# A change to a kernel

A Trainium2 kernel in raw Bass. Each change is traced through the code before it is run; then its result is given, and at the end why.

## The inputs

From the reference program:

~~~python
D_MODEL = 1024
BATCH = 1
SEQ = 128
DEPTH = 1
DEC_BATCH = 1
DEC_SEQ = 1024
PAST_LEN = 256
GRID_W = 64
MIX_WIDTH = D_MODEL
POOL_WIDTH = MIX_WIDTH // 4
POOL_WINDOWS = (2, 4, 8, 16)
N_POOL_GROUPS = len(POOL_WINDOWS)
POOL_GROUP = POOL_WIDTH // N_POOL_GROUPS
NA_WIDTH = MIX_WIDTH // 2
NA_HEAD_DIM = 64
NA_HEADS = NA_WIDTH // NA_HEAD_DIM
NA_ROWS = 8
NA_COLS = 16
Q_BLOCK = 128
DN_WIDTH = MIX_WIDTH - POOL_WIDTH - NA_WIDTH
DN_HEAD_DIM = 64
DN_HEADS = DN_WIDTH // DN_HEAD_DIM
DN_CONV = 4
DN_CHUNK = 64
N_EXPERTS = 16
N_EXPERT_GROUPS = 4
EXPERTS_PER_GROUP = N_EXPERTS // N_EXPERT_GROUPS
TOP_K = 2
D_EXPERT = 512
IN_SIZES = (POOL_WIDTH, NA_WIDTH, NA_WIDTH, NA_WIDTH, 3 * DN_WIDTH, DN_WIDTH, 2 * DN_HEADS, 2 * DN_HEADS)
IN_WIDTH = sum(IN_SIZES)
EPS = 1e-6
F32 = jnp.float32
kernel_name = 'hybrid_pool_natten_deltanet_moe_diffusion_step'
~~~

The reference program's inputs, by name, type and shape:

~~~text
x_prompt: float32 [1, 128, 1024]
x_sample: float32 [1, 1024, 1024]
cache_na_k: float32 [1, 1, 8, 256, 64]
cache_na_v: float32 [1, 1, 8, 256, 64]
state_dn: float32 [1, 1, 2, 4, 64, 64]
c: float32 [1, 1024]
c_ctx: float32 [1024]
norm1_g: float32 [1, 1024]
norm2_g: float32 [1, 1024]
w_ada: float32 [1, 1024, 6144]
b_ada: float32 [1, 6144]
w_in: float32 [1, 1024, 2832]
w_out: float32 [1, 1024, 1024]
w_pool: float32 [1, 4, 64, 64]
pool_scale: float32 [1, 256]
q_norm_g: float32 [1, 64]
k_norm_g: float32 [1, 64]
rpb: float32 [1, 8, 15, 31]
dn_conv_w: float32 [1, 4, 768]
dn_a_log: float32 [1, 2, 4]
dn_dt_bias: float32 [1, 2, 4]
dn_norm_g: float32 [1, 64]
w_router: float32 [1024, 16]
b_router: float32 [16]
w_gate: float32 [1, 16, 1024, 512]
w_up: float32 [1, 16, 1024, 512]
w_down: float32 [1, 16, 512, 1024]
~~~

## The kernel

This version passes the check below. Parts that the changes do not touch are left out, as marked.

~~~python
import concourse.bass as bass
from concourse import mybir
F32 = mybir.dt.float32
U32 = mybir.dt.uint32
F32R = mybir.dt.float32r
ALU = mybir.AluOpType
ACT = mybir.ActivationFunctionType
AX = mybir.AxisListType
P = 128
D = 1024
KD = D // P
CTX, LAT = 128, 1024
N_TOK = CTX + LAT
NT = N_TOK // P
POOL_W, NA_W, DN_W = 256, 512, 256
HEAD = 64
NA_H, DN_H = NA_W // HEAD, DN_W // HEAD
# ... lines 18 to 21 left out
EPS = 1e-6
NEG = -1e30
GRID = 64
RPB_W = 31
RPB_REP = 66
RPB_ROW = RPB_REP * RPB_W
# ... lines 28 to 30 left out
POOL_ROW = POOL_LAT + LAT + POOL_PAD
# ... lines 32 to 34 left out
CAP = 256
UNITS = 6
UNIT_X, UNIT_H = 7, 6
OVER = (2 * N_TOK - 2 * CAP) // P
# ... lines 39 to 44 left out
COL_Z = COL_DN + 3 * DN_W
ADA_EARLY = 2 * D // 512
# ... lines 47 to 58 stand in the diff
GROUPS = [(COL_Z, DN_W + 4 * DN_H, "zba", 0, 37880, 40056),
          (COL_DN, 256, "dn", 0, 30824, 32872),
# ... lines 61 to 71 left out
def load_projection(sp, s, d, g):
    col, width = GROUPS[g][:2]
    src = d["w_in"][0].rearrange("(k p) n -> p k n", p=P)[:, :, col:col + width]
    sp.dma_start(s.w_whole[g], src).then_inc(s.w_loaded[g], 16)
class Store:
    pass
def views(nc, s):
# ... lines 79 to 96 left out
        v = nc.alloc_sbuf_tensor_at(name, [P, n], dtype, offset=base + 4 * at)[:, :]
        return v.rearrange("p (a b) -> p a b", a=shape[0]) if len(shape) == 2 else v
# ... lines 99 to 104 stand in the diff
    s.level = [view(CST["level"][0] + 192 * b, 3, HEAD) for b in range(6)]
    s.colmask, s.before, s.ones = cst("colmask"), cst("before"), cst("ones")
    s.grid16, s.token, s.over_id = cst("grid16"), cst("token"), cst("over_id")
    at = CST_W
    s.mod_a1 = view(at, KD, 2); at += 16
    s.mod_b1 = view(at, KD, 2); at += 16
    s.gain1 = view(at, KD); at += 8
    s.epsc = view(at, 1); at += 1
    s.ss = view(at, NT); at += NT
    s.rstd = view(at, NT); at += NT
    s.qgain = view(at, 1); at += 1
    s.kgain = view(at, 1); at += 1
# ... lines 117 to 128 stand in the diff
    s.pool_fm = view(12288, 2, POOL_ROW)
    s.qkv_fm = view(14656, 6, CONV_ROW)
# ... lines 131 to 135 left out
    for g, (_, width, _, _, x_at, high_at) in enumerate(GROUPS):
        s.w_whole.append(parts(f"w_whole{g}", x_at, KD, width, dtype=F32))
# ... lines 138 to 145 stand in the diff
    s.kcT = view(47092, 4, PAST)
    s.vc_tm = view(48116, 2, NA_W)
    s.kc_tm = view(49140, 2, NA_W)
    s.sq_ring = [view(50164 + 512 * i, 512) for i in range(2)]
    s.qk_ss = view(51188, 2 * NT * NA_H)
    s.qk_r = view(51332, 2 * NT * NA_H)
# ... lines 152 to 155 left out
    s.bias = [view(21604 + 896 * i, 14, GRID) for i in range(4)]
# ... lines 157 to 163 left out
    at = 26248
# ... lines 165 to 178 left out
    at = 37876
# ... lines 180 to 209 left out
    at = 52000
# ... lines 211 to 216 left out
    at = 27648
# ... lines 218 to 244 left out
    s.further_idx = view(41984, 1).bitcast(U32)
    s.g2_row = view(12288, 2, D)
# ... lines 247 to 393 stand in the diff
    for g, (_, width, kind, first, _, _) in enumerate(GROUPS):
        if kind in ("dn", "pool"):
# ... lines 396 to 413 left out
        c = (i - first) // 6
        return c if i >= first and (i - first) % 6 == 0 and c < 6 else None
# ... lines 416 to 440 stand in the diff
        @block.scalar
        def _(act):
            def split(g):
                act.wait_ge(s.w_loaded[g], 16)
# ... lines 445 to 457 stand in the diff
                if conv_row(i - 1) is not None:
# ... lines 459 to 476 stand in the diff
                c = conv_row(i)
                if c is None:
                    continue
                if c == 0:
                    dve.wait_ge(taps_in, 64)
                    dve.wait_ge(padded, 3)
                    dve.wait_ge(act_out, LAST_DN // 2 + 1)
                    dve.wait_ge(dve_out, (LAST_DN + 1) // 2)
                if c >= 1:
                    dve.wait_ge(conv_silu, c)
                u, out = s.qkv_fm[:, c], s.conv
                nc.vector.tensor_scalar(out, u[:, 0:NJ], s.taps[:, c, 0:1], None, ALU.mult).then_inc(conv_chain, 1)
                for k in range(1, 4):
                    dve.wait_ge(conv_chain, 3 * c + k)
                    nc.vector.scalar_tensor_tensor(out, u[:, k:k + NJ], s.taps[:, c, k:k + 1], out, ALU.mult,
# ... lines 492 to 500 stand in the diff
                for k in range(KD):
                    for n_pass, (a, b) in enumerate(((0, 0), (0, 1), (1, 0))):
                        first, last = (k, n_pass) == (0, 0), (k, n_pass) == (KD - 1, 2)
                        if wc:
                            mm = nc.tensor.matmul(out_of(i), w[a][:, k, wc[0]:wc[0] + wc[1]], h[b][t0 // THIRD][:, k, :], start=first, stop=last)
# ... lines 506 to 511 stand in the diff
    squared, summed, std_done, r_done = sem("qk_squared"), sem("qk_summed"), sem("qk_std_done"), sem("qk_r_done")
    scaled, turned, out = sem("qk_scaled"), sem("qk_turned"), sem("qk_out")
# ... lines 514 to 516 left out
    with nc.Block() as block:
        @block.sync
        def _(sp):
# ... lines 520 to 525 left out
            sp.dma_start(s.kgain_row, d["k_norm_g"].to_broadcast([P, HEAD])).then_inc(gain_in, 16)
            sp.wait_ge(kn_done, 1)
            sp.dma_start(d["out_k"][0, 0].rearrange("h p d -> p h d"),
                         s.kn_ctx.rearrange("p (h d) -> p h d", h=NA_H)).then_inc(kn_stored, 16)
            sp.wait_ge(kn_stored, 16)
        @block.scalar
        def _(act):
            for j, (t, w) in enumerate(tiles):
                if j >= 2:
                    act.wait_ge(summed, j - 1)
                nc.scalar.activation(s.sq_ring[j % 2], tm[w][:, t, :], ACT.Square).then_inc(squared, 1)
            act.wait_ge(summed, len(tiles))
            nc.scalar.activation(s.qk_r, s.qk_ss, ACT.Sqrt, bias=s.epsc, scale=1.0 / HEAD).then_inc(std_done, 1)
            for i in range(2):
                act.wait_ge(kc_turned, i + 1)
                nc.scalar.copy(s.kcT[:, :, i * P:(i + 1) * P], s.bank[4 + i].rearrange("p (a b) -> p a b", a=4)).then_inc(kc_out, 1)
            for j, (t, w) in enumerate(tiles):
                act.wait_ge(turned, j + 1)
                dst = (s.qT, s.kT)[w][:, :, t * P:(t + 1) * P]
                nc.scalar.activation(dst, s.bank[j % 4].rearrange("p (a b) -> p a b", a=4), ACT.Copy,
                                     scale=(s.qgain, s.kgain)[w]).then_inc(out, 1)
        @block.vector
        def _(dve):
            for j, (t, w) in enumerate(tiles):
                dve.wait_ge(squared, j + 1)
                nc.vector.tensor_reduce(s.qk_ss[:, j * NA_H:(j + 1) * NA_H],
                                        s.sq_ring[j % 2].rearrange("p (h d) -> p h d", h=NA_H), AX.X, ALU.add).then_inc(summed, 1)
            dve.wait_ge(std_done, 1)
            nc.vector.reciprocal(s.qk_r, s.qk_r).then_inc(r_done, 1)
# ... lines 555 to 565 left out
        def _(pe):
            pe.wait_ge(cache_in, 64)
            for i in range(2):
                for hp in range(4):
                    tr = nc.tensor.transpose(s.bank[4 + i][:, hp * P:(hp + 1) * P], s.kc_tm[:, i, hp * P:(hp + 1) * P], s.ident)
                tr.then_inc(kc_turned, 1)
            for j, (t, w) in enumerate(tiles):
# ... lines 573 to 575 left out
                for hp in range(4):
                    tr = nc.tensor.transpose(s.bank[j % 4][:, hp * P:(hp + 1) * P], tm[w][:, t, hp * P:(hp + 1) * P], s.ident)
# ... lines 578 to 580 left out
    rows, kh = LAT // GRID, 8
# ... lines 582 to 587 left out
def stage_attention(nc, s, d):
    sem = s.sem
    bias_in, bias_ready = [sem(f"bias_in{i}") for i in range(4)], sem("bias_ready")
    scored, neg_max, weighted = sem("at_scored"), sem("at_neg_max"), sem("at_weighted")
    turned, act_out, dve_out = sem("at_turned"), sem("at_act_out"), sem("at_dve_out")
    part_max, zero_set, rows_zeroed = sem("at_part_max"), sem("zero_rows_set"), sem("rows_zeroed")
    inverse, mixed, mixed_read, chain = [sem("at_" + n) for n in ("inverse", "mixed", "mixed_read", "chain")]
# ... lines 595 to 606 left out
        t, r0, n, _ = tiles[q]
# ... lines 608 to 618 left out
        at = 2 * (j % 4) + par
        return v[:, at:at + 1]
    with nc.Block() as block:
# ... lines 622 to 627 stand in the diff
                    sp.wait_ge(bias_ready, h - 3)
                for a in range(2):
                    src = bass.AP(tensor=d["rpb_rows"].tensor, offset=(h * 15 + 1 - a) * RPB_ROW + 15,
                                  ap=[[RPB_W - 1, GRID], [RPB_ROW, 14], [1, GRID]])
                    sp.dma_start(s.bias[h % 4][a * GRID:(a + 1) * GRID], src).then_inc(bias_in[h % 4], 16)
        @block.gpsimd
        def _(pool):
            nc.gpsimd.memset(s.zero_rows, 0.0).then_inc(zero_set, 1)
            def masked_bias(h):
                b, m = s.bias[h % 4], s.bias_mid[h % 4]
                pool.wait_ge(bias_in[h % 4], 32 * (h // 4 + 1))
                nc.gpsimd.tensor_tensor(b, s.colmask.unsqueeze(1).to_broadcast([P, 14, GRID]), b, ALU.subtract).then_inc(chain, 1)
                pool.wait_ge(chain, 3 * h + 1)
                nc.gpsimd.tensor_copy(m, b[:, 2:11, :]).then_inc(chain, 1)
                pool.wait_ge(chain, 3 * h + 2)
                nc.gpsimd.memset(m[0:GRID, 8, :], -NEG)
                nc.gpsimd.memset(m[GRID:P, 0, :], -NEG).then_inc(chain, 1)
                pool.wait_ge(chain, 3 * h + 3)
# ... lines 646 to 657 left out
        def _(act):
            def turned_out(j, par):
                n = min(len(blocks(pairs[j][1])), 4) * P
                act.wait_ge(turned, 2 * j + 2 - par)
                nc.scalar.copy(s.wT[par][:, 0:n], flipped(par)[:, 0:n]).then_inc(act_out, 1)
            def weigh(j, par):
                act.wait_ge(neg_max, 2 * j + par + 1)
                w = weights(j, par)[:, 0:width(pairs[j][1])]
                nc.scalar.activation(w, w, ACT.Exp, scale=-1.0, bias=column(s.at_nm, j, par),
                                     accum_out=column(s.at_sum, j, par)).then_inc(weighted, 1)
# ... lines 668 to 676 left out
        def _(dve):
# ... lines 678 to 694 left out
            def biased_max(j, par):
# ... lines 696 to 708 left out
                else:
                    bias = s.bias_mid[h % 4] if n == 9 else s.bias[h % 4][:, m0:m0 + n, :]
# ... lines 711 to 716 left out
                    nc.vector.tensor_scalar(w[:, 0:PAST], scores(par)[:, 0:PAST], 1.0, m1, ALU.mult, ALU.min,
                                            accum_out=nm).then_inc(neg_max, 1)
# ... lines 719 to 762 left out
            def turn(j, par):
                for b, (col, n, _, _) in enumerate(blocks(pairs[j][1])):
                    tr = nc.tensor.transpose(flipped(par)[0:n, b * P:(b + 1) * P], weights(j, par)[:, col:col + n], s.ident)
                tr.then_inc(turned, 1)
# ... lines 767 to 799 left out
LATE = list(range(ADA_EARLY, 5 * D // 512))
def load_late(sp, s, d, i):
    src = d["w_ada"][0].rearrange("(k p) n -> p k n", p=P)[:, :, LATE[i] * 512:(LATE[i] + 1) * 512]
# ... lines 803 to 807 left out
    rows_done, rows_ready = s.sem("late_rows_done"), s.sem("late_rows_ready")
    sem = s.sem
    small_in, chain = sem("dn_small_in"), sem("dn_chain")
    k_turned, v_turned, k_out, v_out = sem("dn_k_turned"), sem("dn_v_turned"), sem("dn_k_out"), sem("dn_v_out")
    q_squared, k_squared, q_summed, k_summed = sem("dn_q_squared"), sem("dn_k_squared"), sem("dn_q_summed"), sem("dn_k_summed")
    std_done, r_done, r_spread, k_scaled = sem("dn_std"), sem("dn_r"), sem("dn_r_spread"), sem("dn_k_scaled")
    sig_done, abs_done, exp_done, ln_done, g_done = [sem("dn_" + n) for n in ("sig", "abs", "exp", "ln", "g")]
# ... lines 815 to 991 left out
    sem = s.sem
    both = lambda name: [sem(f"{name}_{x}") for x in "ab"]
# ... lines 994 to 1011 left out
    def place(n, r):
        return order(n).index(r)
# ... lines 1014 to 1490 left out
    sem = s.sem
    wp_in, mapped, pool_out = sem("w_pool_in"), sem("pool_mapped"), sem("pool_out")
    gain_in, squared, summed, std_done, chain, z_turned, z_done = [sem("fin_" + n) for n in ("gain", "sq", "sum", "std", "chain", "z_turned", "z")]
    finished, turned, dn_out = sem("dn_finished"), sem("mix_turned"), sem("mix_out")
    w_in, g_in, x_in = [sem(f"w_out_in{i}") for i in range(2)], sem("g1_in"), [sem(f"xr_in{i}") for i in range(2)]
    product, gated, added = sem("out_product"), sem("out_gated"), sem("out_added")
    rows_in, n2_squared, n2_std, n2_rstd, a_done, h_half, h_ready = [sem("n2_" + n) for n in ("in", "sq", "std", "rstd", "a", "half", "ready")]
# ... lines 1498 to 1573 left out
            def turn(t):
                if t >= 1:
                    pe.wait_ge(dn_out, t)
                for p in range(2):
                    for c in range(2):
                        cols = slice((2 * p + c) * HEAD, (2 * p + c + 1) * HEAD)
                        for rows in sides:
                            mm = nc.tensor.matmul(s.bank[4][rows, cols], s.o_dn[rows, t, cols], s.ident64[rows, :], start=True, stop=True)
                mm.then_inc(turned, 1)
# ... lines 1583 to 1703 left out
def stage_route(nc, s, d):
    sem = s.sem
    b_in, sig_done, chain, mask_ready, counted = [sem("rt_" + n) for n in ("bias", "sig", "chain", "mask", "counted")]
    slots_ready, scattered, read_back = sem("slots_ready"), sem("slots_scattered"), sem("slots_read")
    g2_in, b_in2, g2_done, g2_ready, g2_stored = sem("g2_ada_in"), sem("g2_bias_in"), sem("g2_done"), sem("g2_ready"), sem("g2_stored")
    R = s.route
# ... lines 1710 to 1728 left out
        def _(act):
            nc.scalar.activation(R["score"], s.bank[7][:, 0:NT * N_EXP], ACT.Sigmoid).then_inc(sig_done, 1)
        @block.gpsimd
        def _(pool):
            pool.wait_ge(slots_ready, 1)
            for t in range(NT):
                for which in (s.slot_hi, s.slot_lo):
                    nc.gpsimd.indirect_dma_start(out=d["slot_token"], out_offset=bass.IndirectOffsetOnAxis(ap=which[:, t:t + 1], axis=0),
                                                 in_=s.token_id[:, t:t + 1], in_offset=None).then_inc(scattered, 16)
            pool.wait_ge(scattered, 16 * 2 * NT)
        @block.tensor
        def _(pe):
            pe.wait_ge(mask_ready, 1)
            nc.tensor.matmul(s.bank[5][:, 0:NT * N_EXP], s.before, R["mask"], start=True, stop=True)
            nc.tensor.matmul(s.bank[6][:, 0:NT * N_EXP], s.ones, R["mask"], start=True, stop=True).then_inc(counted, 1)
            pe.wait_ge(g2_in, 32)
            for i in range(2):
                for k in range(KD):
                    mm = nc.tensor.matmul(s.bank[i][0:2, :], s.silu[:, k, :], s.g2_ring[i][:, k, :], start=(k == 0), stop=(k == KD - 1))
            mm.then_inc(g2_done, 1)
# ... lines 1749 to 1834 left out
    src = d[kind][0, e].rearrange("(k p) n -> p k n", p=P)
# ... lines 1836 to 1838 left out
    src = unit_source(d, j)
    sp.dma_start(s.unit_x[j % UNIT_X].rearrange("p (k n) -> p k n", n=src.shape[2]), src).then_inc(s.unit_in[j % UNIT_X], 16)
def stage_experts(nc, s, d):
    sem = s.sem
    high_done, low_done, first_half = sem("unit_high"), sem("unit_low"), sem("first_half")
    gathered, turned, rows_high, rows_low = sem("gathered"), sem("hg_turned"), sem("rows_high"), sem("rows_low")
    gate_up, silu_done, hid_done = sem("gate_up"), sem("hid_silu"), sem("hid_done")
# ... lines 1846 to 1863 left out
        def _(sp):
            for j in range(UNIT_X, N_UNITS):
                multiplied(sp, j - UNIT_X)
                load_unit(sp, s, d, j)
        @block.gpsimd
        def _(pool):
            for e in range(N_EXP):
                if e >= 1:
                    pool.wait_ge(turned, 2 * e)
                for i in range(2):
                    nc.gpsimd.indirect_dma_start(out=s.hg_rows[:, i, :], out_offset=None, in_=d["h2_rows"],
                                                 in_offset=bass.IndirectOffsetOnAxis(ap=s.slot_idx[:, 2 * e + i:2 * e + i + 1], axis=0)
                                                 ).then_inc(gathered, 16)
        @block.scalar
        def _(act):
            def split(j):
                if j >= N_UNITS:
                    return
                act.wait_ge(s.unit_in[j % UNIT_X], 16 * (j // UNIT_X + 1))
                if j >= UNIT_H:
                    multiplied(act, j - UNIT_H)
                nc.scalar.copy(s.unit_high[j % UNIT_H], s.unit_x[j % UNIT_X]).then_inc(high_done, 1)
# ... lines 1886 to 1926 left out
            def split(j):
                if j >= N_UNITS:
                    return
                dve.wait_ge(high_done, j + 1)
                nc.vector.tensor_tensor(s.unit_low[j % UNIT_X], s.unit_x[j % UNIT_X], s.unit_high[j % UNIT_H].bitcast(F32), ALU.subtract).then_inc(low_done, 1)
# ... lines 1932 to 1973 left out
            def turn(e):
                pe.wait_ge(gathered, 32 * (e + 1))
                for i in range(2):
                    if e >= 2:
                        pe.wait_ge(y_act, 2 * (e - 2) + i + 1)
                        pe.wait_ge(y_dve, 2 * (e - 2) + i + 1)
                    for k in range(KD):
                        tr = nc.tensor.transpose(s.bank[2 * i + k // 4][:, (k % 4) * P:(k % 4 + 1) * P],
                                                 s.hg_rows[:, i, k * P:(k + 1) * P], s.ident)
                    tr.then_inc(turned, 1)
# ... lines 1984 to 2027 left out
def stage_further(nc, s, d):
# ... lines 2029 to 2033 left out
    sem = s.sem
    idx_in, w_in, rows_in, turned, out = sem("fu_idx"), sem("fu_w"), sem("fu_rows"), sem("fu_turned"), sem("fu_out")
    gate_up, silu_done, hid_ready, down, y_ready, stored = [sem("fu_" + n) for n in ("gate_up", "silu", "hid", "down", "y", "stored")]
    counted = [idx_in, w_in, turned, out, gate_up, silu_done, hid_ready, down, y_ready, stored]
    with nc.If(n_over > 0):
        with nc.Fori(0, OVER) as o:
            with nc.Block() as block:
                @block.sync
                def _(sp):
# ... lines 2043 to 2045 left out
                    for j, kind in enumerate(kinds):
                        src = d[kind][0].rearrange("e (k p) n -> p (e k) n", p=P)
# ... lines 2048 to 2053 left out
                def _(pool):
                    pool.wait_ge(idx_in, 16)
                    nc.gpsimd.indirect_dma_start(out=s.hg[0][:, 0, :], out_offset=None, in_=d["h2_rows"],
                                                 in_offset=bass.IndirectOffsetOnAxis(ap=s.further_idx, axis=0)).then_inc(rows_in, 16)
                    pool.wait_ge(rows_in, o * 16 + 16)
                @block.tensor
                def _(pe):
                    pe.wait_ge(rows_in, o * 16 + 16)
                    for k in range(KD):
                        tr = nc.tensor.transpose(s.bank[k // 4][:, (k % 4) * P:(k % 4 + 1) * P], s.hg[0][:, 0, k * P:(k + 1) * P], s.ident)
# ... lines 2064 to 2079 left out
                def _(act):
                    act.wait_ge(turned, 1)
                    for half in range(2):
                        nc.scalar.copy(s.hgT[0][:, 4 * half:4 * half + 4, 0:P], s.bank[half].rearrange("p (a b) -> p a b", a=4)).then_inc(out, 1)
                    for f in range(FB):
                        act.wait_ge(gate_up, f + 1)
                        nc.scalar.activation(s.further_gate[:, f, :], s.bank[2 + f][:, 0:P], ACT.Silu).then_inc(silu_done, 1)
                @block.vector
                def _(dve):
                    for f in range(FB):
                        dve.wait_ge(silu_done, f + 1)
                        nc.vector.tensor_tensor(s.hid[0][:, f, 0:P], s.further_gate[:, f, :], s.bank[2 + f][:, P:2 * P], ALU.mult).then_inc(hid_ready, 1)
                    dve.wait_ge(down, 1)
                    for half in range(2):
                        nc.vector.tensor_copy(s.y_ring[0][:, half * 512:(half + 1) * 512], s.bank[6 + half]).then_inc(y_ready, 2)
# ... lines 2095 to 2098 left out
def stage_combine(nc, s, d):
    sem = s.sem
    g_in, in_hi, in_lo = sem("g2_in"), [sem(f"y_hi{i}") for i in range(3)], [sem(f"y_lo{i}") for i in range(3)]
    weighted, summed, gated, ready, stored = sem("y_weighted"), sem("y_summed"), sem("y_gated"), sem("y_ready"), s.out_sem["y_out"]
    with nc.Block() as block:
        @block.sync
        def _(sp):
            for c in range(2):
                sp.dma_start(s.g2_row[:, c, :], d["mod_rows"][c:c + 1, 5 * D:6 * D].to_broadcast([P, D])).then_inc(g_in, 16)
            for t in range(NT):
                sp.wait_ge(ready, t + 1)
                dst = d["out_y_prompt"][0] if t == 0 else d["out_y_sample"][0, (t - 1) * P:t * P, :]
                sp.dma_start(dst, s.x1[:, t, :]).then_inc(stored, 16)
            sp.wait_ge(stored, 16 * NT)
        @block.gpsimd
        def _(pool):
            for t in range(NT):
                if t >= 3:
                    pool.wait_ge(ready, t - 2)
                for buf, idx, got in ((s.y_hi, s.slot_hi, in_hi), (s.y_lo, s.slot_lo, in_lo)):
                    nc.gpsimd.indirect_dma_start(out=buf[t % 3], out_offset=None, in_=d["slot_rows"],
                                                 in_offset=bass.IndirectOffsetOnAxis(ap=idx[:, t:t + 1], axis=0)).then_inc(got[t % 3], 16)
        @block.scalar
        def _(act):
            for t in range(NT):
                a = s.y_hi[t % 3]
                act.wait_ge(in_hi[t % 3], 16 * (t // 3 + 1))
                nc.scalar.activation(a, a, ACT.Copy, scale=s.w_hi[:, t:t + 1]).then_inc(weighted, 1)
        @block.vector
        def _(dve):
# ... lines 2129 to 2137 left out
            for t in range(NT):
# ... lines 2139 to 2141 left out
                nc.vector.tensor_tensor(s.x1[:, t, :], s.x1[:, t, :], s.y_hi[t % 3], ALU.add).then_inc(ready, 1)
def constants():
    import numpy as np
    i = np.arange(P)
# ... lines 2146 to 2151 stand in the diff
        "before": i[:, None] < i[None, :],
        "ones": np.ones((P, P)),
        "grid16": np.tile(np.arange(16) * CAP, (P, 1)),
        "over_id": np.tile(np.arange(OVER), (P, 1)),
        "token": np.arange(NT)[None, :] * P + i[:, None],
    }
    a, b = (i % HEAD)[:, None], np.arange(HEAD)[None, :]
    out["ident64"] = a == b
# ... lines 2160 to 2173 left out
    out["colmask"] = np.where((k >= start) & (k < start + 16), 0.0, -NEG)
    return np.concatenate([np.asarray(out[n], np.float32) for n in CST], axis=1)
def pool_counts():
    import numpy as np
    out = np.ones((P, 2, POOL_ROW), np.float32)
    for g, win in enumerate((2, 4, 8, 16)):
        for at, n in ((POOL_CTX, CTX), (POOL_LAT, LAT)):
            t = np.arange(n)
# ... lines 2182 to 2188 stand in the diff
    "cache_na_v": (1, 1, NA_H, PAST, HEAD), "state_dn": (1, 1, 2, DN_H, HEAD, HEAD), "c": (1, D), "c_ctx": (D,),
    "norm1_g": (1, D), "norm2_g": (1, D), "w_ada": (1, D, 6 * D), "b_ada": (1, 6 * D), "w_in": (1, D, IN_W),
    "w_out": (1, D, D), "w_pool": (1, 4, HEAD, HEAD), "pool_scale": (1, POOL_W), "q_norm_g": (1, HEAD),
    "k_norm_g": (1, HEAD), "dn_conv_w": (1, 4, 3 * DN_W), "dn_a_log": (1, 2, DN_H), "dn_dt_bias": (1, 2, DN_H),
# ... lines 2193 to 2195 left out
def declare(nc, inputs):
# ... lines 2197 to 2210 left out
    d["rpb_rows"] = nc.dram_tensor("rpb_rows", (NA_H * 15, RPB_ROW), F32).ap()
    d["mod_rows"] = nc.dram_tensor("mod_rows", (2, 6 * D), F32).ap()
    d["h2_rows"] = nc.dram_tensor("h2_rows", (N_TOK, D), F32).ap()
    d["slot_token"] = nc.dram_tensor("slot_token", (SLOTS, 1), U32).ap()
    d["slot_rows"] = nc.dram_tensor("slot_rows", (SLOTS, D), F32).ap()
# ... lines 2216 to 2221 stand in the diff
    s.WORDS = 53208
    views(nc, s)
    psum = nc.alloc_psum_tensor("psum", [P, 8 * 512], F32)
    s.bank = [psum[:, 512 * i:512 * (i + 1)] for i in range(8)]
    s.grams = [psum[:, 512 * (3 * i + 1):512 * (3 * i + 3)].rearrange("p (a b) -> p a b", a=8) for i in range(2)]
    s.conv = psum[:, 2048:2048 + CONV_ROW - 3]
    s.pair = [psum[:, 1024 * i:1024 * (i + 1)] for i in range(4)]
    return arrays, d, [n for n, _ in outs], s
def run_stage(nc, s, d, stage):
    held = []
    def sem(name):
        held.append(nc.alloc_semaphore(name))
        return held[-1]
    s.sem = sem
# ... lines 2236 to 2247 left out
~~~

## The check

Each version is built for the chip and then run in the instruction-level simulator with its race detector on. The run must end, and the outputs must be finite and agree with the reference within bounds. A version can fail by a data race, a semaphore race, a deadlock, NaN or inf, wrong values, a read of memory that it has not written, or a refusal by the build. The simulator fills memory that was never written with NaN and refuses most reads of bytes that still belong to an earlier tile.

## Change 1, to the kernel above

~~~diff
--- before.py
+++ after.py
@@ -47,12 +47,13 @@
 ADA_ALL = 6 * D // 512
 CST = {}
 _at = 0
-for _name, _n in (("ident", P), ("tri_f", P), ("tri_b", P), ("block", P), ("ident64", HEAD), ("tri64", 3 * HEAD),
+for _name, _n in (("ident", P), ("pick", 2), ("tri_f", P), ("tri_b", P), ("block", P), ("ident64", HEAD), ("tri64", 3 * HEAD),
                   ("cap", 3 * HEAD), ("floor", 3 * HEAD), ("level", 6 * 3 * HEAD), ("colmask", GRID), ("before", P), ("ones", P),
                   ("grid16", 16), ("token", NT), ("over_id", OVER)):
     CST[_name] = (_at, _n)
     _at += _n
 CST_W = _at
+FIRST_CST = P + 2
 THIRD = N_TOK // 3
 def tile_of_third(v, t):
     return v[t // 3][:, :, (t % 3) * P:(t % 3 + 1) * P]
@@ -99,6 +100,7 @@
     s.view = view
     s.cst = view(0, CST_W)
     cst = lambda name, *shape: view(CST[name][0], *(shape or (CST[name][1],)))
+    s.pick = cst("pick")
     s.ident, s.tri_f, s.tri_b, s.block = cst("ident"), cst("tri_f"), cst("tri_b"), cst("block")
     s.ident64, s.tri64 = cst("ident64"), cst("tri64", 3, HEAD)
     s.cap, s.floor = cst("cap", 3, HEAD), cst("floor", 3, HEAD)
@@ -117,12 +119,14 @@
     s.pscale = view(at, 2); at += 2
     s.taps = view(at, 6, 4); at += 24
     s.silu = view(at, KD, 2); at += 16
-    s.cond = view(at, KD, 2); at += 16
+    s.bias1 = view(at, 2 * KD); at += 16
     assert at <= 3072, at
     B = 3072
-    s.mod = view(B, 2 * D)
     s.ada_ring = [view(B + 2 * D + i * 4096, KD, 512) for i in range(ADA_EARLY)]
-    s.b_ada = view(30820, 2 * D)
+    s.mod_part = [view(35428 + 512 * i, 512) for i in range(2)]
+    s.vector_rows = view(36452, P)
+    s.silu_wide = view(36580, KD, 32)
+    s.junk1 = view(42232, D)
     s.hT_high = [parts(f"hT_high{i}", B + 3072 * i, KD, THIRD) for i in range(3)]
     s.hT_whole = [parts(f"hT_whole{i}", 43992 + 3072 * i, KD, THIRD, dtype=F32) for i in range(3)]
     s.hT_low = [parts(f"hT_low{i}", 43992 + 3072 * i, KD, THIRD) for i in range(3)]
@@ -138,8 +142,6 @@
         s.w_low.append(parts(f"w_low{g}", x_at, KD, width))
         s.w_high.append(parts(f"w_high{g}", high_at, KD, width))
     s.x_all = view(21604, NT, D)
-    s.xn_ring = [view(30820 + 1024 * i, D) for i in range(3)]
-    s.junk = view(33892, D)
     s.zero_rows = view(11776, D // 2)
     s.qT = view(37876, 4, N_TOK)
     s.kT = view(42484, 4, N_TOK)
@@ -247,147 +249,20 @@
     s.y_hi = [view(14336 + D * i, D) for i in range(3)]
     s.y_lo = [view(17408 + D * i, D) for i in range(3)]
     s.big_a = view(37876, NT * DN_W)
-def stage_modulation(nc, s, d):
+def stage_front(nc, s, d):
     sem = s.sem
-    loaded, exp_done = sem("small_loaded"), sem("cond_exp_done")
+    ident_in, rows_in, consts_in, small_in = sem("ident_in"), sem("vector_rows_in"), sem("consts_in"), sem("small_in")
     ada_in = [sem(f"ada_in{i}") for i in range(ADA_EARLY)]
-    silu_done, rows_done, copied = sem("silu_done"), sem("mod_rows_done"), sem("mod_rows_copied")
-    squared = sem("n1_squared")
-    stored, turned, chain = sem("mod_rows_stored"), sem("mod_turned"), sem("mod_chain")
-    eps_set = sem("eps_set")
-    w_ada = d["w_ada"][0].rearrange("(k p) n -> p k n", p=P)
-    NB = ADA_EARLY
-    with nc.Block() as block:
-        @block.sync
-        def _(sp):
-            sp.dma_start(s.cst, d["consts"]).then_inc(loaded, 16)
-            with nc.allow_non_contiguous_dma(reason="small vectors onto partitions"):
-                sp.dma_start(s.cond[:, :, 0], d["c_ctx"].rearrange("(k p) -> p k", p=P)).then_inc(loaded, 16)
-                sp.dma_start(s.cond[:, :, 1], d["c"][0].rearrange("(k p) -> p k", p=P)).then_inc(loaded, 16)
-                sp.dma_start(s.gain1, d["norm1_g"][0].rearrange("(k p) -> p k", p=P)).then_inc(loaded, 16)
-                for h in range(2):
-                    rows = slice(h * HEAD, (h + 1) * HEAD)
-                    sp.dma_start(s.qgain[rows, :], d["q_norm_g"].rearrange("a b -> b a")).then_inc(loaded, 16)
-                    sp.dma_start(s.kgain[rows, :], d["k_norm_g"].rearrange("a b -> b a")).then_inc(loaded, 16)
-                sp.dma_start(s.pscale, d["pool_scale"][0].rearrange("(k p) -> p k", p=P)).then_inc(loaded, 16)
-            for i in range(2):
-                sp.dma_start(s.b_ada[i:i + 1, :], d["b_ada"][:, 0:2 * D]).then_inc(loaded, 16)
-            for n in range(NB):
-                sp.dma_start(s.ada_ring[n], w_ada[:, :, n * 512:(n + 1) * 512]).then_inc(ada_in[n], 16)
-            for t in range(NT):
-                src = d["x_prompt"][0] if t == 0 else d["x_sample"][0, (t - 1) * P:t * P, :]
-                sp.dma_start(s.x_all[:, t, :], src).then_inc(s.x_in[t], 16)
-            sp.dma_start(d["rpb_rows"].rearrange("r (n w) -> r n w", w=RPB_W),
-                         d["rpb"][0].rearrange("h r w -> (h r) w").unsqueeze(1).to_broadcast([NA_H * 15, RPB_REP, RPB_W])).then_inc(stored, 16)
-            sp.wait_ge(stored, 16)
-        @block.scalar
-        def _(act):
-            act.wait_ge(loaded, 16 * 11)
-            act.wait_ge(eps_set, 1)
-            nc.scalar.activation(s.silu, s.cond, ACT.Silu).then_inc(silu_done, 1)
-            for t in range(NT):
-                act.wait_ge(s.x_in[t], 16)
-                nc.scalar.activation(s.junk, s.x_all[:, t, :], ACT.Square, accum_out=s.ss[:, t:t + 1]).then_inc(squared, 1)
-                act.wait_ge(squared, t + 1)
-            nc.scalar.activation(s.rstd, s.ss, ACT.Sqrt, bias=s.epsc, scale=1.0 / D)
-        @block.vector
-        def _(dve):
-            nc.vector.memset(s.epsc, EPS).then_inc(eps_set, 1)
-            for n in range(NB):
-                dve.wait_ge(rows_done, n + 1)
-                if n == 0:
-                    dve.wait_ge(loaded, 16 * 11)
-                cols = slice(n * 512, (n + 1) * 512)
-                nc.vector.tensor_tensor(s.mod[0:2, cols], s.bank[n % 2][0:2, :], s.b_ada[0:2, cols],
-                                        ALU.add).then_inc(copied, 1)
-            nc.vector.tensor_scalar(s.qgain, s.qgain, -HEAD ** -0.5, None, ALU.mult)
-            dve.wait_ge(turned, 1)
-            tr = s.bank[2][:, 0:32].rearrange("p (v k c) -> p v k c", v=2, k=KD)
-            nc.vector.tensor_copy(s.mod_b1, tr[:, 0])
-            for c in range(2):
-                nc.vector.scalar_tensor_tensor(s.mod_a1[:, :, c], tr[:, 1, :, c], 1.0, s.gain1, ALU.add, ALU.mult)
-        @block.tensor
-        def _(pe):
-            pe.wait_ge(silu_done, 1)
-            for n in range(NB):
-                pe.wait_ge(ada_in[n], 16)
-                if n >= 2:
-                    pe.wait_ge(copied, n - 1)
-                for k in range(KD):
-                    mm = nc.tensor.matmul(s.bank[n % 2][0:2, :], s.silu[:, k, :], s.ada_ring[n][:, k, :],
-                                          start=(k == 0), stop=(k == KD - 1))
-                mm.then_inc(rows_done, 1)
-            pe.wait_ge(copied, NB)
-            for v in range(2):
-                for k in range(KD):
-                    at = (v * KD + k) * 2
-                    tr = nc.tensor.transpose(s.bank[2][:, at:at + 2], s.mod[0:2, v * D + k * P:v * D + (k + 1) * P],
-                                             s.ident[0:2, 0:2])
-            tr.then_inc(turned, 1)
-def stage_norm1(nc, s, d):
-    sem = s.sem
-    rstd_done, high_done = sem("n1_rstd_done"), sem("n1_high")
-    xn_ready, turned, act_out, dve_out = sem("xn_ready"), sem("xn_turned"), sem("n1_act_out"), sem("n1_dve_out")
-    def place(t):
-        return [s.bank[2 * (t % 2)], s.bank[2 * (t % 2) + 1]]
-    with nc.Block() as block:
-        @block.sync
-        def _(sp):
-            load_projection(sp, s, d, 0)
-        @block.scalar
-        def _(act):
-            for t in range(NT):
-                act.wait_ge(turned, t + 1)
-                c = 0 if t == 0 else 1
-                for k in range(KD // 2):
-                    ps = place(t)[k // 4][:, (k % 4) * P:(k % 4 + 1) * P]
-                    nc.scalar.activation(tile_of_third(s.hT_whole, t)[:, k], ps, ACT.Identity, bias=s.mod_b1[:, k, c:c + 1],
-                                         scale=s.mod_a1[:, k, c:c + 1]).then_inc(act_out, 1)
-                act.wait_ge(act_out, 4 * (t + 1))
-                act.wait_ge(dve_out, 4 * (t + 1))
-                nc.scalar.copy(tile_of_third(s.hT_high, t), tile_of_third(s.hT_whole, t)).then_inc(high_done, 1)
-        @block.gpsimd
-        def _(pool):
-            for t in range(NT):
-                pool.wait_ge(high_done, t + 1)
-                nc.gpsimd.tensor_tensor(tile_of_third(s.hT_low, t), tile_of_third(s.hT_whole, t),
-                                        tile_of_third(s.hT_high, t).bitcast(F32), ALU.subtract)
-        @block.vector
-        def _(dve):
-            nc.vector.reciprocal(s.rstd, s.rstd).then_inc(rstd_done, 1)
-            dve.wait_ge(rstd_done, 1)
-            def scale_rows(t):
-                if t >= 3:
-                    dve.wait_ge(turned, t - 2)
-                nc.vector.tensor_scalar(s.xn_ring[t % 3], s.x_all[:, t, :], s.rstd[:, t:t + 1], None,
-                                        ALU.mult).then_inc(xn_ready, 1)
-            scale_rows(0)
-            scale_rows(1)
-            for t in range(NT):
-                if t + 2 < NT:
-                    scale_rows(t + 2)
-                dve.wait_ge(turned, t + 1)
-                c = 0 if t == 0 else 1
-                for k in range(KD // 2, KD):
-                    ps = place(t)[k // 4][:, (k % 4) * P:(k % 4 + 1) * P]
-                    nc.vector.tensor_scalar(tile_of_third(s.hT_whole, t)[:, k], ps, s.mod_a1[:, k, c:c + 1],
-                                            s.mod_b1[:, k, c:c + 1], ALU.mult, ALU.add).then_inc(dve_out, 1)
-        @block.tensor
-        def _(pe):
-            for t in range(NT):
-                pe.wait_ge(xn_ready, t + 1)
-                if t >= 2:
-                    pe.wait_ge(act_out, 4 * (t - 1))
-                    pe.wait_ge(dve_out, 4 * (t - 1))
-                for k in range(KD):
-                    tr = nc.tensor.transpose(place(t)[k // 4][:, (k % 4) * P:(k % 4 + 1) * P],
-                                             s.xn_ring[t % 3][:, k * P:(k + 1) * P], s.ident)
-                tr.then_inc(turned, 1)
-def stage_project(nc, s, d):
-    sem = s.sem
+    wide_set, vectors_turned, silu_done, vectors_out = sem("wide_set"), sem("vectors_turned"), sem("silu_done"), sem("vectors_out")
+    rows_done, partial_out, mod_turned, mod_chain, mod_done = [sem("mod_" + n) for n in ("rows_done", "partial_out", "turned", "chain", "done")]
+    eps_set, squared, std_done, rstd_done = sem("eps_set"), sem("n1_squared"), sem("n1_std"), sem("n1_rstd")
+    xn_ready, turned, n_act, n_dve, n_high, n_low = [sem("n1_" + n) for n in ("ready", "turned", "act_out", "dve_out", "high", "low")]
     product, act_out, dve_out, padded, v_stored = sem("proj_product"), sem("proj_act_out"), sem("proj_dve_out"), sem("proj_padded"), s.out_sem["v_stored"]
     high_done, low_done = sem("w_high"), sem("w_low")
     taps_in, conv_chain, conv_done, conv_silu = sem("taps_in"), sem("conv_chain"), sem("conv_done"), sem("conv_silu")
+    w_ada = d["w_ada"][0].rearrange("(k p) n -> p k n", p=P)
+    NB = ADA_EARLY
+    NV = 3 * KD + 2 * KD
     NJ = CONV_ROW - 3
     tm_dst = {"q": s.q_tm, "k": s.k_tm, "v": s.v_tm, "zba": s.zba}
     units = []
@@ -416,25 +291,42 @@
     def out_of(i):
         g, wc, (t0, n), _ = units[i]
         return s.bank[i % 4][:, 0:(n if wc else GROUPS[g][1])]
+    def place(t):
+        return [s.bank[4 + 2 * (t % 2)], s.bank[5 + 2 * (t % 2)]]
+    vectors = s.bank[3][:, 0:NV]
     with nc.Block() as block:
         @block.sync
         def _(sp):
-            with nc.allow_non_contiguous_dma(reason="conv taps onto partitions"):
-                for k in range(4):
-                    sp.dma_start(s.taps[:, :, k], d["dn_conv_w"][0, k].rearrange("(c p) -> p c", p=P)).then_inc(taps_in, 16)
-            for g in range(1, len(GROUPS)):
+            for n in range(NB):
+                sp.dma_start(s.ada_ring[n], w_ada[:, :, n * 512:(n + 1) * 512]).then_inc(ada_in[n], 16)
+            load_projection(sp, s, d, 0)
+            for t in range(NT):
+                src = d["x_prompt"][0] if t == 0 else d["x_sample"][0, (t - 1) * P:t * P, :]
+                sp.dma_start(s.x_all[:, t, :], src).then_inc(s.x_in[t], 16)
+            load_projection(sp, s, d, 1)
+            sp.dma_start(s.cst[:, FIRST_CST:CST_W], d["consts"][:, FIRST_CST:CST_W]).then_inc(consts_in, 16)
+            sp.wait_ge(turned, NT)
+            for g in range(2, len(GROUPS)):
                 if FREE_AFTER[g] is not None:
                     sp.wait_ge(product, last_of[FREE_AFTER[g]] + 1)
                 load_projection(sp, s, d, g)
+            sp.dma_start(d["rpb_rows"].rearrange("r (n w) -> r n w", w=RPB_W),
+                         d["rpb"][0].rearrange("h r w -> (h r) w").unsqueeze(1).to_broadcast([NA_H * 15, RPB_REP, RPB_W])).then_inc(s.rpb_stored, 16)
             sp.wait_ge(act_out, LAST_V // 2 + 1)
             sp.wait_ge(dve_out, (LAST_V + 1) // 2)
             sp.dma_start(d["out_v"][0, 0].rearrange("h p d -> p h d"),
                          s.v_tm[:, 0, :].rearrange("p (h d) -> p h d", h=NA_H)).then_inc(v_stored, 16)
             sp.wait_ge(v_stored, 16)
+            sp.wait_ge(consts_in, 16)
         @block.gpsimd
         def _(pool):
+            pool.wait_ge(mod_turned, NB)
             for at, n in ((0, 1), (CONV_CTX + CTX, 3), (CONV_LAT + LAT, 2)):
                 nc.gpsimd.memset(s.qkv_fm[:, :, at:at + n], 0.0).then_inc(padded, 1)
+            for t in range(NT):
+                pool.wait_ge(n_high, t + 1)
+                nc.gpsimd.tensor_tensor(tile_of_third(s.hT_low, t), tile_of_third(s.hT_whole, t),
+                                        tile_of_third(s.hT_high, t).bitcast(F32), ALU.subtract).then_inc(n_low, 1)
             pool.wait_ge(product, LAST_V + 1)
             for at, n in ((0, POOL_PAD), (POOL_CTX + CTX, POOL_PAD), (POOL_LAT + LAT, POOL_PAD)):
                 nc.gpsimd.memset(s.pool_fm[:, :, at:at + n], 0.0)
@@ -445,13 +337,57 @@
                 if HIGH_AFTER[g] is not None:
                     act.wait_ge(product, last_of[HIGH_AFTER[g]] + 1)
                 nc.scalar.copy(s.w_high[g], s.w_whole[g]).then_inc(high_done, 1)
-            split(0)
-            split(1)
-            for i in range(0, len(units), 2):
+            def evict(i):
                 act.wait_ge(product, i + 1)
                 for a, b, dst in units[i][3]:
                     ins = nc.scalar.copy(dst, out_of(i)[:, a:b])
                 ins.then_inc(act_out, 1)
+            def deviate(t):
+                act.wait_ge(squared, t + 1)
+                nc.scalar.activation(s.rstd[:, t:t + 1], s.ss[:, t:t + 1], ACT.Sqrt, bias=s.epsc, scale=1.0 / D).then_inc(std_done, 1)
+            act.dma_start(s.vector_rows[0:KD, :], d["c_ctx"].rearrange("(k p) -> k p", p=P)).then_inc(rows_in, 16)
+            act.dma_start(s.vector_rows[KD:2 * KD, :], d["c"][0].rearrange("(k p) -> k p", p=P)).then_inc(rows_in, 16)
+            act.dma_start(s.vector_rows[2 * KD:3 * KD, :], d["norm1_g"][0].rearrange("(k p) -> k p", p=P)).then_inc(rows_in, 16)
+            act.dma_start(s.vector_rows[3 * KD:NV, :], d["b_ada"][0, 0:2 * D].rearrange("(k p) -> k p", p=P)).then_inc(rows_in, 16)
+            act.dma_start(s.cst[:, 0:FIRST_CST], d["consts"][:, 0:FIRST_CST]).then_inc(ident_in, 16)
+            act.wait_ge(vectors_turned, 1)
+            act.wait_ge(wide_set, 1)
+            cond = vectors[:, 0:2 * KD].rearrange("p (c k) -> p k c", c=2)
+            nc.scalar.activation(s.silu, cond, ACT.Silu).then_inc(silu_done, 1)
+            nc.scalar.activation(s.silu_wide[:, :, 0:2], cond, ACT.Silu).then_inc(silu_done, 1)
+            with nc.allow_non_contiguous_dma(reason="small vectors onto partitions"):
+                for h in range(2):
+                    rows = slice(h * HEAD, (h + 1) * HEAD)
+                    act.dma_start(s.qgain[rows, :], d["q_norm_g"].rearrange("a b -> b a")).then_inc(small_in, 16)
+                    act.dma_start(s.kgain[rows, :], d["k_norm_g"].rearrange("a b -> b a")).then_inc(small_in, 16)
+                act.dma_start(s.pscale, d["pool_scale"][0].rearrange("(k p) -> p k", p=P)).then_inc(small_in, 16)
+                for k in range(4):
+                    act.dma_start(s.taps[:, :, k], d["dn_conv_w"][0, k].rearrange("(c p) -> p c", p=P)).then_inc(taps_in, 16)
+            act.wait_ge(eps_set, 1)
+            split(0)
+            deviate(0)
+            deviate(1)
+            for t in range(NT):
+                if t + 2 < NT:
+                    deviate(t + 2)
+                if t == 0:
+                    act.wait_ge(mod_done, 3)
+                act.wait_ge(turned, t + 1)
+                c = 0 if t == 0 else 1
+                for k in range(KD // 2):
+                    ps = place(t)[k // 4][:, (k % 4) * P:(k % 4 + 1) * P]
+                    nc.scalar.activation(tile_of_third(s.hT_whole, t)[:, k], ps, ACT.Identity, bias=s.mod_b1[:, k, c:c + 1],
+                                         scale=s.mod_a1[:, k, c:c + 1]).then_inc(n_act, 1)
+                act.wait_ge(n_act, 4 * (t + 1))
+                act.wait_ge(n_dve, 4 * (t + 1))
+                nc.scalar.copy(tile_of_third(s.hT_high, t), tile_of_third(s.hT_whole, t)).then_inc(n_high, 1)
+                if t == 6:
+                    split(1)
+                if t >= 2 and t % 2 == 0:
+                    evict(t - 2)
+            evict(NT - 1)
+            for i in range(NT + 1, len(units), 2):
+                evict(i)
                 for g in range(2, len(GROUPS)):
                     if split_after(g) == i:
                         split(g)
@@ -459,18 +395,70 @@
                     c = conv_row(i - 1)
                     act.wait_ge(conv_done, c + 1)
                     nc.scalar.activation(s.qkv_fm[:, c, 0:NJ], s.conv, ACT.Silu).then_inc(conv_silu, 1)
+            act.wait_ge(small_in, 16 * 5)
         @block.vector
         def _(dve):
             def split(g):
                 dve.wait_ge(high_done, g + 1)
                 nc.vector.tensor_tensor(s.w_low[g], s.w_whole[g], s.w_high[g].bitcast(F32), ALU.subtract).then_inc(low_done, 1)
-            split(0)
-            split(1)
-            for i in range(1, len(units), 2):
+            def evict(i):
                 dve.wait_ge(product, i + 1)
                 for a, b, dst in units[i][3]:
                     ins = nc.vector.tensor_copy(dst, out_of(i)[:, a:b])
                 ins.then_inc(dve_out, 1)
+            def square(t):
+                dve.wait_ge(s.x_in[t], 16)
+                nc.vector.scalar_tensor_tensor(s.junk1, s.x_all[:, t, :], 1.0, s.x_all[:, t, :], ALU.mult, ALU.mult,
+                                               accum_out=s.ss[:, t:t + 1]).then_inc(squared, 1)
+            def scale_rows(t):
+                dve.wait_ge(std_done, t + 1)
+                nc.vector.reciprocal(s.rstd[:, t:t + 1], s.rstd[:, t:t + 1]).then_inc(rstd_done, 1)
+                dve.wait_ge(rstd_done, t + 1)
+                nc.vector.tensor_scalar(s.x_all[:, t, :], s.x_all[:, t, :], s.rstd[:, t:t + 1], None,
+                                        ALU.mult).then_inc(xn_ready, 1)
+            nc.vector.memset(s.silu_wide, 0.0).then_inc(wide_set, 1)
+            nc.vector.memset(s.epsc, EPS).then_inc(eps_set, 1)
+            dve.wait_ge(vectors_turned, 1)
+            nc.vector.tensor_copy(s.gain1, vectors[:, 2 * KD:3 * KD]).then_inc(vectors_out, 1)
+            nc.vector.tensor_copy(s.bias1, vectors[:, 3 * KD:NV]).then_inc(vectors_out, 1)
+            for n in range(NB):
+                dve.wait_ge(rows_done, n + 1)
+                if n >= 2:
+                    dve.wait_ge(mod_turned, n - 1)
+                nc.vector.tensor_copy(s.mod_part[n % 2], s.bank[n % 2]).then_inc(partial_out, 1)
+            dve.wait_ge(mod_turned, NB)
+            dve.wait_ge(vectors_out, 2)
+            tr = s.bank[2][:, 0:32].rearrange("p (v k c) -> p v k c", v=2, k=KD)
+            nc.vector.tensor_tensor(s.mod_b1, tr[:, 0], s.bias1[:, 0:KD].unsqueeze(2).to_broadcast([P, KD, 2]), ALU.add).then_inc(mod_done, 1)
+            nc.vector.tensor_tensor(s.mod_a1, tr[:, 1], s.bias1[:, KD:2 * KD].unsqueeze(2).to_broadcast([P, KD, 2]), ALU.add).then_inc(mod_chain, 1)
+            dve.wait_ge(mod_chain, 1)
+            for c in range(2):
+                nc.vector.scalar_tensor_tensor(s.mod_a1[:, :, c], s.mod_a1[:, :, c], 1.0, s.gain1, ALU.add, ALU.mult).then_inc(mod_done, 1)
+            square(0)
+            square(1)
+            split(0)
+            scale_rows(0)
+            dve.wait_ge(mod_done, 3)
+            for t in range(NT):
+                if t + 2 < NT:
+                    square(t + 2)
+                if t + 1 < NT:
+                    scale_rows(t + 1)
+                dve.wait_ge(turned, t + 1)
+                c = 0 if t == 0 else 1
+                for k in range(KD // 2, KD):
+                    ps = place(t)[k // 4][:, (k % 4) * P:(k % 4 + 1) * P]
+                    nc.vector.tensor_scalar(tile_of_third(s.hT_whole, t)[:, k], ps, s.mod_a1[:, k, c:c + 1],
+                                            s.mod_b1[:, k, c:c + 1], ALU.mult, ALU.add).then_inc(n_dve, 1)
+                if t == 7:
+                    split(1)
+                if t >= 3 and t % 2 == 1:
+                    evict(t - 2)
+            evict(NT - 2)
+            dve.wait_ge(small_in, 16 * 5)
+            nc.vector.tensor_scalar(s.qgain, s.qgain, -HEAD ** -0.5, None, ALU.mult)
+            for i in range(NT, len(units), 2):
+                evict(i)
                 for g in range(2, len(GROUPS)):
                     if split_after(g) + 1 == i:
                         split(g)
@@ -492,9 +480,36 @@
                                                    ALU.add).then_inc(conv_chain if k < 3 else conv_done, 1)
         @block.tensor
         def _(pe):
-            for i, (g, wc, (t0, n), _) in enumerate(units):
+            def mod_rows(n):
+                pe.wait_ge(ada_in[n], 16)
+                if n >= 2:
+                    pe.wait_ge(partial_out, n - 1)
+                for k in range(KD):
+                    j = k % 4
+                    mm = nc.tensor.matmul(s.bank[n % 2][32 * j:32 * (j + 1), :], s.silu_wide[:, k, :], s.ada_ring[n][:, k, :],
+                                          start=(k < 4), stop=(k >= 4))
+                mm.then_inc(rows_done, 1)
+            def mod_turn(n):
+                pe.wait_ge(partial_out, n + 1)
+                for q in range(4):
+                    at = (4 * n + q) * 2
+                    mm = nc.tensor.matmul(s.bank[2][:, at:at + 2], s.mod_part[n % 2][:, q * P:(q + 1) * P], s.pick, start=True, stop=True)
+                mm.then_inc(mod_turned, 1)
+            def turn(t):
+                pe.wait_ge(xn_ready, t + 1)
+                if t >= 2:
+                    pe.wait_ge(n_act, 4 * (t - 1))
+                    pe.wait_ge(n_dve, 4 * (t - 1))
+                for k in range(KD):
+                    tr = nc.tensor.transpose(place(t)[k // 4][:, (k % 4) * P:(k % 4 + 1) * P],
+                                             s.x_all[:, t, k * P:(k + 1) * P], s.ident)
+                tr.then_inc(turned, 1)
+            def unit(i):
+                g, wc, (t0, n), _ = units[i]
                 if i == 0 or units[i - 1][0] != g:
                     pe.wait_ge(low_done, g + 1)
+                if i < NT:
+                    pe.wait_ge(n_low, i + 1)
                 if i >= 4:
                     pe.wait_ge(act_out if i % 2 == 0 else dve_out, (i - 4) // 2 + 1)
                 w, h = (s.w_high[g], s.w_low[g]), (s.hT_high, s.hT_low)
@@ -506,6 +521,25 @@
                         else:
                             mm = nc.tensor.matmul(out_of(i), tile_of_third(h[a], t0 // P)[:, k], w[b][:, k, :], start=first, stop=last)
                 mm.then_inc(product, 1)
+            pe.wait_ge(ident_in, 16)
+            pe.wait_ge(rows_in, 64)
+            nc.tensor.transpose(vectors, s.vector_rows[0:NV, :], s.ident[0:NV, 0:NV]).then_inc(vectors_turned, 1)
+            pe.wait_ge(silu_done, 2)
+            for n in range(NB):
+                mod_rows(n)
+                if n >= 1:
+                    mod_turn(n - 1)
+            mod_turn(NB - 1)
+            turn(0)
+            for t in range(NT):
+                if t + 1 < NT:
+                    turn(t + 1)
+                if t == 0:
+                    pe.wait_ge(vectors_out, 2)
+                    pe.wait_ge(mod_done, 3)
+                unit(t)
+            for i in range(NT, len(units)):
+                unit(i)
 def stage_heads(nc, s, d):
     sem = s.sem
     cache_in, gain_in = sem("cache_in"), sem("kgain_row_in")
@@ -622,6 +656,7 @@
         @block.sync
         def _(sp):
             load_late(sp, s, d, 0)
+            sp.wait_ge(s.rpb_stored, 16)
             for h in range(NA_H):
                 if h >= 4:
                     sp.wait_ge(neg_max, 2 * Q * (h // 2 - 1))
@@ -2146,6 +2181,7 @@
     same = (i[:, None] // HEAD) == (i[None, :] // HEAD)
     out = {
         "ident": np.eye(P),
+        "pick": i[:, None] % 32 == np.arange(2)[None, :],
         "tri_f": same & (i[:, None] <= i[None, :]),
         "tri_b": same & (i[:, None] >= i[None, :]),
         "block": same,
@@ -2182,7 +2218,7 @@
             count = np.clip(t + win - win // 2, 0, n) - np.clip(t - win // 2, 0, n)
             out[HEAD * (g % 2):HEAD * (g % 2 + 1), g // 2, at:at + n] = 1.0 / count
     return out
-STAGES = [stage_modulation, stage_norm1, stage_project, stage_heads, stage_attention,
+STAGES = [stage_front, stage_heads, stage_attention,
           stage_dn_prepare, stage_dn_scan, stage_output, stage_route, stage_experts, stage_further, stage_combine]
 IN_SHAPES = {
     "x_prompt": (1, CTX, D), "x_sample": (1, LAT, D), "cache_na_k": (1, 1, NA_H, PAST, HEAD),
@@ -2216,6 +2252,7 @@
     s = Store()
     s.out_sem = {name: nc.alloc_semaphore(name) for name in ("v_stored", "kn_stored", "state_out", "y_out")}
     s.x_in = [nc.alloc_semaphore(f"x_in{i}") for i in range(NT)]
+    s.rpb_stored = nc.alloc_semaphore("rpb_stored")
     s.late_in = [nc.alloc_semaphore(f"late_in{i}") for i in range(3)]
     s.w_loaded = [nc.alloc_semaphore(f"w_in_loaded{i}") for i in range(len(GROUPS))]
     s.unit_in = [nc.alloc_semaphore(f"unit_in{i}") for i in range(UNIT_X)]
~~~

### Trace

1. Hunks in diff order.
 - CST gains "pick" (2 columns) after "ident"; FIRST_CST = 130.
 - views: s.pick and bias1 (in cond's place) are added. mod, b_ada, xn_ring and junk go. New are mod_part (35428, 2 x 512), vector_rows (36452), silu_wide (36580, 256 words) and junk1 (42232).
 - Three stages become stage_front. Banks 0-1 hold modulation partials, 2 their turn, 3 vectors then units, 4-7 turned x rows.
 - SP: load order, `sp.wait_ge(turned, NT)`, rpb store on s.rpb_stored. Pool: gate on mod_turned, hT_low with n_low.
 - ACT and DVE: evict helpers, interleaved norm and units 0..8. PE: mod_rows, mod_turn, turn, unit.
 - Attention waits s.rpb_stored; constants gains pick; STAGES and a semaphore change.

2. Constants. The sum is 130 + 384 + 64 + 3*192 + 1152 + 64 + 256 + 16 + 9 + 14 = 2665. The small views add 119, giving 2784, under `assert at <= 3072`. pick is `i[:, None] % 32 == np.arange(2)`, shape (128, 2), in dictionary-by-name order. The ident_in DMA brings columns 0..129, so ident and pick are both present before PE's first use (`pe.wait_ge(ident_in, 16)`). The rest lands under consts_in, which SP waits for before the block ends.

3. Vector transpose. The four DMAs fill rows 0-7, 8-15, 16-23 and 24-39, so NV = 40 and rows_in = 64 is their exact sum. The result is bank 3 columns 0..39. `"p (c k) -> p k c"` gives c_ctx as c = 0 and c as c = 1, as before. gain1 takes 16:24, bias1 24:40.

4. Modulation arithmetic. For each n, k = 0..3 start quadrants j = 0..3 and k = 4..7 add to them. Could start in quadrant 1 clear quadrant 0? The Trainium skill's PSUM page limits a first matmul's clearing to the quadrants it writes, so the partials stand. M = 32 fits each column strip. silu_wide is zero in columns 2..31, so all 128 rows are finite. mod_turn contracts with pick and sums rows 32j + c over j. Column (4n + q)*2 runs 0..30, matching `(v k c)`; v = 0 is the shift and v = 1 the scale, as in the removed code. The bias is added afterwards through bias1, and a1 gets +1 times gain.

5. Partial reuse. n = 2: PE waits partial_out 1 before refilling bank 0; DVE waits mod_turned 1 before refilling mod_part[0]. n = 3 waits 2 and 2. PE order is mod_rows(0), mod_rows(1), mod_turn(0), mod_rows(2), so no cycle forms.

6. Bank handover. unit(0) on bank 0 follows mod_turn(2), which waited partial_out 3; bank 1 follows partial_out 4. Banks 2 and 3 are guarded by `pe.wait_ge(mod_done, 3)`, `pe.wait_ge(vectors_out, 2)` and silu_done 2.

7. Bank 3 readers. After vectors_turned, ACT reads cond while DVE reads gain1 and bias1, with no order between them. Is this a conflict? The PSUM page reports two engines reading one bank and quadrant together as a collision on silicon. Neither writes the bank, so no value is unordered. Whether the check's detector flags read against read is not shown. This stays open as the main risk.

8. Space aliasing. ada_ring is 5120..21504. hT_high (3072..12288) is written after turned, hence after all mod_rows reads. qkv_fm padding waits `mod_turned, NB`. w_whole[0] is 37880..40056, w_high[0] is 40056..42232, junk1 42232..43256, hT_whole from 43992: disjoint. Group 1 covers 30824..34920, after x_all's end at 30820 and before mod_part. zba's address is left out. Later group loads follow turned 9, after the final square and the last x_all read.

9. Norm loop. DVE square(0), square(1), split(0), scale_rows(0); ACT deviate(0) needs squared 1. At t = 0 DVE issues square(2) and scale_rows(1); ACT deviate(2) needs squared 3. turn(2) needs n_act 4 and n_dve 4. The in-place scaling follows std_done, which follows squared of the same tile.

10. junk1 is overwritten by square(0) and square(1) without a completion wait; the removed ACT loop had `act.wait_ge(squared, t + 1)`. Nobody reads junk1, and the skill describes VectorE as strict FIFO with a pipe flush between held operations. The values in ss are separate columns. Detector policy on a same-engine overwrite is not printed.

11. accum_out on `scalar_tensor_tensor` with op1 mult must sum the squares. Elsewhere `tensor_scalar` with ALU.min accumulates a minimum into nm, so the reduction rule may follow op1. The Trainium skill does not say for this form; open, though no printed line shows a product.

12. Units inside the loop. PE runs turn(0), turn(1), unit(0), turn(2), unit(1). ACT at t = 2 evicts 0, DVE at t = 3 evicts 1. unit(4) needs act_out 1, unit(5) dve_out 1, unit(8) act_out 3, which is evict(4) at t = 6. ACT split(1) at t = 6 precedes DVE split(1) at t = 7. Last trip: ACT evict(6) then evict(8); DVE evict(7), then i = 9, 11. Counts stay in order and no cycle is seen.

13. Later splits. ACT's loop now starts at 10 and DVE's at 9. If split_after(2) were 8 the split would never run and PE would hang. split_after's lines are left out.

14. Remaining waits. small_in is five DMAs, 80. taps_in stays 64. conv uses banks 4-6 after act_out and dve_out past the last DN units, long after norm reads. rpb_rows is read only after s.rpb_stored reaches 16.

15. Weighing: the new ordering closes wherever lines are printed. The riskiest access is the shared bank 3 read; its later overwrite is closed by `pe.wait_ge(vectors_out, 2)` and silu_done. No certain fault was found, so a pass is forecast, with the reader overlap, accumulator rule and hidden split_after as residual risk.

Verdict before the run: it passes the check (chance of passing: 63 in 100).

### Result

The version failed with a data race.

~~~text
PsumBankConflict: PSUM bank conflict (core 0): Activation READ(psum) and the earlier DVE READ(psum) both use PSUM bank 3, partitions 0-31, and nothing orders them: the earlier instruction is DVE instruction #4 and engine Activation is only synchronized with DVE instructions through #1.
Prior Instruction I-430 : DVE TensorCopy out=[dt.float32@arena_set+2768:[[53208, 128], [1, 16]]] in=[dt.float32@psum_set+1560:[[4096, 128], [1, 16]]]  update:S[vectors_out]++1
Current Instruction I-187 : ACT Activation wait:S[wide_set]>=1 out=[dt.float32@arena_set+2752:[[53208, 128], [1, 16]]] in=[dt.float32@psum_set+1536:[[4096, 128], [1, 8], [8, 2]], 0, 1, 0] func=ActivationFunctionType.Silu  update:S[silu_done]++1
~~~

## Trying a fix

Step 7 found it: the ACT READ is the Silu over bank 3 columns 0..15, the DVE READ is #4, the `s.gain1` copy; ACT knows DVE only through #1. A repair must order both Silus and both copies. DVE waiting for silu_done 2 covers all pairs.

~~~diff
--- before.py
+++ after.py
@@ -420,4 +420,5 @@
             nc.vector.memset(s.epsc, EPS).then_inc(eps_set, 1)
             dve.wait_ge(vectors_turned, 1)
+            dve.wait_ge(silu_done, 2)
             nc.vector.tensor_copy(s.gain1, vectors[:, 2 * KD:3 * KD]).then_inc(vectors_out, 1)
             nc.vector.tensor_copy(s.bias1, vectors[:, 3 * KD:NV]).then_inc(vectors_out, 1)
~~~

Both Silus complete before either DVE copy reads bank 3. No cycle forms: ACT needs only vectors_turned and wide_set, and wide_set comes from a DVE memset issued before the new wait. The norm loop splits its banks between the engines, so the slip is not repeated there. The remaining risk is hidden: the unordered overwrites of junk1 in step 10, the accumulator rule and split_after. None is certain, so a pass is favoured. Chance of passing: 70 in 100.

The patched version failed with a data race.

~~~text
RaceCondition: Single-core race (core 0)
WRITE(arena) without proper synchronization with prior op WRITE(arena) which is DVE instruction #13, but this WRITE is only synchronized with DVE instructions through #10.
Prior Instruction I-450 : DVE TensorScalarPtr wait:S[x_in0]>=16 out=[dt.float32@arena_set+42232:[[53208, 128], [1, 1024]], dt.float32@arena_set+2706:[[53208, 128], [1, 1]]] in=[dt.float32@arena_set+21604:[[53208, 128], [1, 1024]], 1, dt.float32@arena_set+21604:[[53208, 128], [1, 1024]]] op0=AluOpType.mult reverse0=False op1=AluOpType.mult reverse1=False apply_transpose=False is_tensor_scalar_addr=False is_scalar_tensor_tensor=True is_tensor_tensor_scan=False negate_second_output=False  update:S[n1_squared]++1
[cut]
~~~

### A second try, on top of the first

The bank 3 conflict no longer shows; the first cause had misnamed its #4, which is the bias1 copy (psum 1560, 16 columns), not the gain1 copy. A fault that it hid now shows, the one in step 10. Prior #13 is square(0): two memsets, two vector copies, four partial copies, `s.mod_b1`, `s.mod_a1` and two mod_done operations precede it. It writes junk1 at 42232 and ss at 2706. The current instruction is cut; it is likely square(1), the next writer of junk1. Its wait on x_in says nothing of DVE, and `dve.wait_ge(mod_chain, 1)` covers only through #10. The change moved the squares to DVE and dropped the removed loop's squared wait. Each square after the first must wait for its predecessor; a wait inside `square` covers every call.

~~~diff
--- before.py
+++ after.py
@@ -409,4 +409,6 @@
             def square(t):
                 dve.wait_ge(s.x_in[t], 16)
+                if t >= 1:
+                    dve.wait_ge(squared, t)
                 nc.vector.scalar_tensor_tensor(s.junk1, s.x_all[:, t, :], 1.0, s.x_all[:, t, :], ALU.mult, ALU.mult,
                                                accum_out=s.ss[:, t:t + 1]).then_inc(squared, 1)
~~~

Before square(t) DVE has already issued t squares, each raising squared by 1, so the wait is exact and cannot deadlock. It orders all nine writers of junk1. mod_part reuse is ordered through mod_turned, and the in-place scaling through std_done. Left as risk are the accumulator rule, the left-out split_after and aliases at left-out addresses, none of which has run yet; a pass is still the likelier outcome. Chance of passing: 73 in 100.

The patched version passed the check.

The run confirms both orderings together; neither wait was shown sufficient alone, and nothing was run on a chip. The first wait removes the bank 3 conflict and gives up the overlap of the Silus with DVE's two copies. The second wait orders writes to a scratch row that nobody reads, so it changes no result and only satisfies the check. ACT could have waited for `vectors_out` instead. The last forecast's "none of which has run yet" is false of the accumulator form: the message already lists square(0), with its ss output, as a prior instruction.

## Why change 1 failed

The rule that decides bank 3 stands on the Trainium skill's PSUM page and in the first message: two engines on one bank and one 32-partition quadrant must be ordered, reads and disjoint columns included. Before the change, `cond` and `gain1` came by DMA into SBUF and `b_ada` was read there, so the reads of these vectors touched no PSUM bank.

The second rule is the check's own: a VectorE write over SBUF bytes that VectorE wrote earlier must be ordered after the earlier write by a wait or an explicit drain, even if nobody reads them. It does not reach TensorE's accumulation in PSUM, where the printed matmuls write the same bytes with no wait between them. Before the change `act.wait_ge(squared, t + 1)` supplied that for the scratch row. No value read depends on `junk1`.

A chip would be harmed if the bank 3 reads overlapped in time: the page measured ScalarE read with VectorE read on one bank and quadrant raising `PSUM_COLLISION`, with colliding readers mostly getting wrong data. Not run on a chip here.

The trace in hindsight. Step 7 found the exact pair of readers and recalled that the PSUM page counts read against read. It then stayed open because "Whether the check's detector flags read against read is not shown". Its line "Neither writes the bank, so no value is unordered" was no excuse, since that page says colliding reads mostly return wrong data. With `dve.wait_ge(vectors_turned, 1)` as the copies' only wait, that was enough for a forecast of failure.

Step 15 called bank 3's reuse closed by `vectors_out` and `silu_done`. Those lines protect the later overwrite, not the two readers, so "the new ordering closes wherever lines are printed" was false.

Step 10 leaned on strict FIFO and the pipe flush for `junk1`, and left the check's rule open. The run of the first try settled it: the check objects to the unordered overwrite. The removed wait that the step itself quoted was the clue. Step 11's accumulator form remains in the patched version, which passed, so it caused no failure. The same holds for the left-out `split_after` lines of step 13.

To carry over. When a change lets two engines access one PSUM bank in the same 32-partition quadrant, look for waits that order the two accesses against each other; disjoint columns and read-only access do not excuse its absence. When a loop moves to another engine, check that the wait guarding its scratch output moved with it, or that another wait orders the same writes.
